# A change to a kernel

A Trainium2 kernel in raw Bass. Each change is traced through the code before it is run; then its result is given, and at the end why.

## The inputs

From the reference program:

~~~python
D_MODEL = 1024
BATCH = 1
SEQ = 256
DEPTH = 1
HEAD_DIM = 64
N_HEADS_MOBA = 8
N_HEADS_SB = 8
D_MOBA = N_HEADS_MOBA * HEAD_DIM
D_SB = N_HEADS_SB * HEAD_DIM
D_MIX = D_MOBA + D_SB
MOBA_BLOCK = 256
MOBA_TOPK = 3
MOBA_Q_CHUNK = 128
SB_Q_BLOCK = 128
REL_BUCKETS = 32
REL_MAX_DIST = 128
PEER_HEADS = 8
PEER_N_KEYS = 128
PEER_N_EXPERTS = PEER_N_KEYS * PEER_N_KEYS
PEER_D_KEY = 256
PEER_TOPK = 16
PEER_TOKEN_CHUNK = 128
PLE_DIM = 256
EPS = 1e-6
kernel_name = "hybrid_moba_stickbreak_peer_layer"
_drawn_inputs = setup_inputs
def setup_inputs(seed: int = 0) -> dict:
    key = jax.random.key(seed)
    ks = jax.random.split(key, 20)
    f = jnp.float32
    nrm = lambda k, shape, s: jax.random.normal(k, shape, f) * s
    gain = lambda k, shape: 1.0 + 0.05 * jax.random.normal(k, shape, f)
    return {
        "x": nrm(ks[0], (BATCH, SEQ, D_MODEL), 1.0),
        "p": nrm(ks[1], (DEPTH, BATCH, SEQ, PLE_DIM), 1.0),
        "rel_bias": nrm(ks[2], (REL_BUCKETS, N_HEADS_MOBA), 0.5),
        "attn_norm": gain(ks[3], (DEPTH, D_MODEL)),
        "w_in": nrm(ks[4], (DEPTH, D_MODEL, 3 * D_MIX), D_MODEL ** -0.5),
        "q_norm": gain(ks[5], (DEPTH, HEAD_DIM)),
        "k_norm": gain(ks[6], (DEPTH, HEAD_DIM)),
        "out_norm_moba": gain(ks[7], (DEPTH, D_MOBA)),
        "out_norm_sb": gain(ks[8], (DEPTH, D_SB)),
        "w_out": nrm(ks[9], (DEPTH, D_MIX, D_MODEL), D_MIX ** -0.5),
        "ffn_norm": gain(ks[10], (DEPTH, D_MODEL)),
        "peer_query": nrm(ks[11], (DEPTH, D_MODEL, PEER_HEADS, PEER_D_KEY), D_MODEL ** -0.5),
        "peer_sub_keys": nrm(ks[12], (DEPTH, 2, PEER_N_KEYS, PEER_D_KEY // 2), (PEER_D_KEY // 2) ** -0.5),
        "peer_u": nrm(ks[13], (DEPTH, PEER_N_EXPERTS, D_MODEL), D_MODEL ** -0.5),
        "peer_v": nrm(ks[14], (DEPTH, PEER_N_EXPERTS, D_MODEL), PEER_HEADS ** -0.5),
        "ple_norm": gain(ks[15], (DEPTH, D_MODEL)),
        "w_ple_gate": nrm(ks[16], (DEPTH, D_MODEL, D_MODEL), D_MODEL ** -0.5),
        "w_ple": nrm(ks[17], (DEPTH, PLE_DIM, D_MODEL), PLE_DIM ** -0.5),
    }
def setup_inputs(seed=0):
    import zlib
    import numpy as np
    out = dict(_drawn_inputs(seed))
    spreads = {}
    factors = {'ple_norm': 8.0}
    for name, (base, spread) in spreads.items():
        noise = np.random.default_rng([zlib.crc32(name.encode()), seed]).standard_normal(out[name].shape)
        drawn = base * np.exp(spread * noise) if base else spread * noise
        out[name] = __import__('jax').numpy.asarray(drawn.astype(out[name].dtype))
    for name, factor in factors.items():
        out[name] = (out[name] * factor).astype(out[name].dtype)
    return out
~~~

## The kernel

This version passes the check below. Parts that the changes do not touch are left out, as marked.

~~~python
from contextlib import ExitStack
import numpy as np
import concourse.bass as bass
from concourse import mybir
P = 128
SEQ = 256
D = 1024
DC = D // P
TT = SEQ // P
HD = 64
NH = 8
REL = 32
N_KEYS = 128
TOPK = 16
PH = 8
PG = 2 * PH
PLE = 256
EPS = 1e-6
SCALE = HD ** -0.5
# ... lines 20 to 34 stand in the diff
Q_M, K_M, Q_S, K_S, V_M, V_S = range(6)
OUT0, QUERY0, N_GROUPS = 6, 8, 12
def layer_program(nc, x, p_t, rel_bias, bucket_onehot, consts, gains, qk_gain, w_in, w_out, w_query,
                  subkeys_t, u_chunks, v_chunks, w_gate, w_ple, out):
    f32, f32r, u32 = mybir.dt.float32, mybir.dt.float32r, mybir.dt.uint32
    ALU, ACT, AX = mybir.AluOpType, mybir.ActivationFunctionType, mybir.AxisListType
    ctx = ExitStack()
    with ctx:
        base = (nc.sbuf_base + 63) // 64 * 64
        sizes = dict(h=2 * D, xt_hi=DC * SEQ, xt_lo=DC * SEQ, cst=5 * P, gains=4 * DC, qkg=32, stats=192)
# ... lines 45 to 48 left out
        ZONE = at
        BIG = ZONE + 4 * 13312
        assert BIG + 4 * P * SEQ <= nc.sbuf_usable_end
        def tile(name, shape, offset, dt=f32):
            return nc.alloc_sbuf_tensor_at(name, shape, dt, offset=offset)
        h = tile("h", [P, TT, D], where["h"])
        xt_hi = tile("xt_hi", [P, DC, SEQ], where["xt_hi"], f32r)
        xt_lo = tile("xt_lo", [P, DC, SEQ], where["xt_lo"], f32r)
# ... lines 57 to 60 left out
        ident, neg_tri, neg_ones, iota = cst[:, 0, :], cst[:, 1, :], cst[:, 2, :], cst[:, 3, :]
# ... lines 62 to 65 left out
        UP = BIG + 4 * 24576
        bias = tile("bias", [P, NH, SEQ], UP)
# ... lines 68 to 73 left out
        slots = tile("slots", [P, N_KEYS, SEQ], BIG)
        scores = tile("scores", [P, TT, PG, N_KEYS], UP + 4 * 4096)
        o = UP
        top_v = tile("top_v", [P, TT, PG, TOPK], ZONE + 4 * 6144)
        top_i = tile("top_i", [P, TT, PG, TOPK], ZONE + 4 * 6656, u32)
        rest = tile("rest", [P, 2, 256], ZONE + 4 * 5120)
        cand = tile("cand", [P, PH, PAIRS], o); o += 4 * PH * PAIRS
        best_v = tile("best_v", [P, TT, PH, TOPK], o); o += 4 * 256
        pos_u = tile("pos_u", [P, 3, PH * TOPK], o, u32); o += 4 * 384
        pos_f = tile("pos_f", [P, 3, PH * TOPK], o); o += 4 * 384
        pos_n = tile("pos_n", [P, PH * TOPK], o); o += 4 * 128
        pos_ab = tile("pos_ab", [P, 2, PH * TOPK], o); o += 4 * 256
        assert o <= UP + 4 * 4096
# ... lines 87 to 92 left out
        pt_raw = tile("pt_raw", [P, 2, SEQ], BIG + 4 * 20480)
        pt_lo = tile("pt_lo", [P, 2, SEQ], BIG + 4 * 20480, f32r)
        pt_hi = tile("pt_hi", [P, 2, SEQ], BIG + 4 * 20992, f32r)
        xs_end = tile("xs_end", [P, TT, D], BIG + 4 * 21504)
        sig = tile("sig", [P, TT, D], BIG + 4 * 24576)
        s0 = tile("s0", [P, NH, P], ZONE)
        s1 = tile("s1", [P, NH, SEQ], ZONE + 4 * 1024)
        square = tile("square", [P, 2 * NH, HD], ZONE)
        probs_t = tile("probs_t", [P, 4, 512], ZONE + 4 * 3072)
        sb_sp = tile("sb_sp", [P, 2, 1536], ZONE + 4 * 5120)
        sb_w = tile("sb_w", [P, 2, 1536], ZONE + 4 * 8192)
        qkt_m = tile("qkt_m", [P, 8, SEQ], ZONE + 4 * 11264)
        xs = tile("xs", [P, TT, D], ZONE + 4 * 5120)
        tab_in = tile("tab_in", [REL + 1, TAB + NH], ZONE + 4 * 8192)
        tab_out = tile("tab_out", [NH, TAB], ZONE + 4 * 9216)
# ... lines 108 to 115 stand in the diff
        o = ZONE + 4 * 11264
        pick_t = tile("pick_t", [P, 3, SEQ], o); o += 4 * 768
# ... lines 118 to 125 stand in the diff
        def end_t(tt, c):
            return bank[2 * tt + c // 4][:, P * (c % 4):P * (c % 4 + 1)]
        def out_bank(g, part, tt):
# ... lines 129 to 135 stand in the diff
            return ctx.enter_context(nc.semaphore(name))
        small_loaded, tab_loaded = sem("small_loaded"), sem("tab_loaded")
        x_loaded = [sem(f"x_loaded{tt}") for tt in range(TT)]
        tab_made, tab_copied = sem("tab_made"), sem("tab_copied")
        tab_stored, bias_loaded = sem("tab_stored"), sem("bias_loaded")
        flip_done, bias_ready = sem("flip_done"), sem("bias_ready")
        w_loaded = [sem("w_loaded0"), sem("w_loaded1")]
# ... lines 143 to 160 left out
        s_done, s_out = sem("s_done"), sem("s_out")
        t_loaded = [sem(f"t_loaded{q}") for q in range(RING)]
        t_hi_ready, t_lo_ready, t_lo_pool = sem("t_hi_ready"), sem("t_lo_ready"), sem("t_lo_pool")
        lanes_ready, ones_ready, late_used = sem("lanes_ready"), sem("ones_ready"), sem("late_used")
        table_row = sem("table_row")
        hid_done, gelu_done = sem("hid_done"), sem("gelu_done")
# ... lines 167 to 174 stand in the diff
        wg_hi_ready, wg_lo_ready = sem("wg_hi_ready"), sem("wg_lo_ready")
        ple_hi, ple_lo = sem("ple_hi"), sem("ple_lo")
        h2_ready, gate_done, sig_ready, y_ready, stored = (
            sem("h2_ready"), sem("gate_done"), sem("sig_ready"), sem("y_ready"), sem("stored"))
        end_t_done, end_hi_ready, end_lo_ready, end_rstd_ready = (sem("end_t_done"), sem("end_hi_ready"),
                                                                  sem("end_lo_ready"), sem("end_rstd_ready"))
        act_step, dve_step = sem("act_step"), sem("dve_step")
        block = ctx.enter_context(nc.Block())
        def u_lo(q, i):
            return t_lo_pool, RING * i + q + 1
# ... lines 185 to 203 left out
        def _(sp):
# ... lines 205 to 223 left out
            sp.dma_start(skew[:, :, :], bass.AP(table, 0, [[1, P], [TAB, NH], [1, SEQ]])).then_inc(bias_loaded, 16)
# ... lines 225 to 235 left out
            with sp.Fori(1, N_KEYS // RING) as i:
                for q in range(RING):
                    sp.wait_ge(hid_done, RING * i + q - RING + 1)
                    load_chunk(u_chunks, q, RING * i + q)
            for q in range(RING):
                sp.wait_ge(hid_done, N_KEYS - RING + q + 1)
# ... lines 242 to 252 left out
            sp.wait_ge(g_lo_ready, 32)
            v_loads(12, 20, True)
            sp.wait_ge(g_lo_ready, 72)
# ... lines 256 to 258 left out
            sp.wait_ge(g_lo_ready, 82)
# ... lines 260 to 266 left out
        def _(act):
            steps = [0]
            def link(ins):
                steps[0] += 1
                ins.then_inc(act_step, 1)
                act.wait_ge(act_step, steps[0])
            def split_group(n):
# ... lines 274 to 276 left out
                nc.scalar.activation(w_hi[:, n % 2, :, :], w_raw[:, n % 2, :, :], ACT.Copy).then_inc(w_hi_ready, 1)
# ... lines 278 to 280 left out
            def root(k, first, last):
                _, ms, rstd = norm_stats(k)
                nc.scalar.activation(rstd[:, first:last], ms[:, first:last], ACT.Sqrt).then_inc(root_ready, 1)
            def transposed_hi(k, b, nth):
                act.wait_ge(xt_done, 4 * k + nth + 1)
# ... lines 286 to 288 left out
            def out_of_psum(n):
                act.wait_ge(*used(n))
                b = 4 if n in (Q_M, Q_S) else 6
                for q in range(2):
                    if n in (Q_M, K_M):
                        dst = qk_nat[:, q, NH * n:NH * (n + 1), :].rearrange("p a b -> p (a b)")
                    else:
                        g = 4 * (n - Q_S) + 2 * q
                        dst = qkt_s[:, g:g + 2, :].rearrange("p a b -> p (a b)")
                    nc.scalar.copy(dst, bank[b + q][:, :]).then_inc(group_out, 1)
# ... lines 299 to 305 left out
            for n in range(2):
                for b in range(4):
                    act.wait_ge(quarter_loaded[4 * n + b], 16)
                    nc.scalar.activation(w_hi[:, n, 2 * b:2 * b + 2, :], w_raw[:, n, 2 * b:2 * b + 2, :],
                                         ACT.Copy).then_inc(quarter_hi, 1)
# ... lines 311 to 313 left out
            nc.scalar.copy(tab_out[:, :], bank[7][0:NH, 0:TAB]).then_inc(tab_copied, 1)
# ... lines 315 to 317 left out
            for b in range(4):
                act.wait_ge(flip_done, b + 1)
                nc.scalar.copy(bias[:, 2 * b:2 * b + 2, :].rearrange("p a b -> p (a b)"), bank[b][:, :]).then_inc(
# ... lines 321 to 325 left out
            for b in range(4):
                act.wait_ge(qkt_done, b + 1)
                nc.scalar.activation(qkt_m[:, 2 * b:2 * b + 2, :].rearrange("p a b -> p (a b)"), bank[b][:, :],
                                     ACT.Copy, scale=qkg[:, b // 2:b // 2 + 1]).then_inc(qkt_out, 1)
# ... lines 330 to 341 left out
            for e in range(2):
                nc.scalar.activation(sb_sp[:, e, :], sb_sp[:, e, :], ACT.Ln, bias=1.0).then_inc(z_softplus, 1)
# ... lines 344 to 346 left out
            for e in range(2):
                act.wait_ge(cum_done, e + 1)
                for b in range(3):
                    nc.scalar.activation(sb_w[:, e, 512 * b:512 * (b + 1)], bank[3 * e + b][:, :], ACT.Exp,
                                         scale=SCALE).then_inc(w_exp, 1)
            act.wait_ge(s_shifted, 1)
            nc.scalar.activation(s0[:, :, :], s0[:, :, :], ACT.Exp).then_inc(s_exp, 1)
            def weights_out(b):
# ... lines 355 to 357 left out
                nc.scalar.copy(probs_t[:, b % 4, :], bank[b][:, :]).then_inc(pt_out, 1)
# ... lines 359 to 364 left out
            for tt in range(TT):
                act.wait_ge(spv_done, tt + 1)
                nc.scalar.copy(o_nat[:, tt, 512:1024], bank[6 + tt][:, :]).then_inc(spv_out, 1)
# ... lines 368 to 383 left out
            for k in range(2):
                nc.scalar.activation(w_hi[:, 0, 4 * k:4 * k + 4, :], w_raw[:, 0, 4 * k:4 * k + 4, :],
                                     ACT.Copy).then_inc(w8_hi_ready, 1)
# ... lines 387 to 398 left out
            def query_part(n):
                act.wait_ge(*used(QUERY0 + n))
                for q in range(2):
                    g = 4 * n + 2 * q
                    nc.scalar.copy(query[:, g:g + 2, :].rearrange("p a b -> p (a b)"),
                                   bank[2 * (n % 2) + q][:, :]).then_inc(query_ready, 1)
            def scores_out(n):
                for tt in range(TT):
                    u = TT * n + tt
                    act.wait_ge(s_done, u + 1)
                    nc.scalar.copy(scores[:, tt, 4 * n:4 * n + 4, :].rearrange("p a b -> p (a b)"),
                                   bank[SCORE_BANKS[u]][:, :]).then_inc(s_out, 1)
# ... lines 411 to 417 left out
            def table_hi(q, count):
                act.wait_ge(t_loaded[q % RING], 16 * count)
                nc.scalar.activation(t_hi[:, q % RING, :], t_raw[:, q % RING, :], ACT.Copy).then_inc(t_hi_ready, 1)
            query_part(3)
            for n in range(LEAD):
                table_hi(n, 1)
            scores_out(2)
            scores_out(3)
            act.wait_ge(s_out, 8)
            nc.scalar.copy(lanes, iota).then_inc(lanes_ready, 1)
            def u_steps(first, last):
                with act.Fori(first // RING, last // RING) as i:
                    for q in range(RING):
                        table_hi(q + LEAD, i + 1 + (q + LEAD) // RING)
                        act.wait_ge(hid_done, RING * i + q + 1)
                        nc.scalar.activation(slots[:, bass.ds(RING * i + q, 1), :].rearrange("p o t -> p (o t)"),
                                             bank[4 + q][:, 0:SEQ], ACT.Gelu).then_inc(gelu_done, 1)
            nc.scalar.preload_act_table(ACT.Gelu)
            def u_gelu(q, i):
# ... lines 437 to 443 stand in the diff
                    act.wait_ge(gate_shifted, TT)
# ... lines 445 to 479 stand in the diff
                    if not first:
                        act.wait_ge(v_used, RING * i + q)
                    gated_hi((q + 1) % 2, RING * i + q + 1)
                if q + LEAD not in skip:
                    table_hi(q + LEAD, i + 1 + (q + LEAD) // RING + N_KEYS // RING)
            def gate_weights_hi(c):
                act.wait_ge(wg_loaded, 16 * DC)
                at = bass.ds(c, 1)
                nc.scalar.activation(wg_hi[:, at, :], wg_raw[:, at, :], ACT.Copy).then_inc(wg_hi_ready, 1)
            for q in range(RING):
                v_step(q, 0, first=(q == 0))
            def v_steps(first, last):
                with act.Fori(first, last) as i:
# ... lines 493 to 496 left out
            act.wait_ge(g_lo_ready, 84)
            for k in range(2):
                nc.scalar.activation(wp_hi[:, k, :], wp_raw[:, k, :], ACT.Copy).then_inc(ple_hi, 1)
                v_steps(23 + k, 24 + k)
            nc.scalar.activation(pt_hi[:, :, :], pt_raw[:, :, :], ACT.Copy).then_inc(ple_hi, 1)
            with act.Fori(25, N_KEYS // RING - 1) as i:
# ... lines 503 to 505 left out
            for q in range(RING):
                v_step(q, N_KEYS // RING - 1, skip=(RING, RING + 1))
                if q >= 2:
                    gate_weights_hi(DC - 4 + q)
            for tt in range(TT):
                for c in range(DC):
                    if c % 4 == 0:
                        act.wait_ge(end_t_done, 2 * tt + c // 4 + 1)
                    ins = nc.scalar.activation(xt_hi[:, c, P * tt:P * (tt + 1)], end_t(tt, c), ACT.Copy,
                                               scale=gain[:, 3, c:c + 1])
# ... lines 516 to 523 left out
            for u, (tt, d0, width, b) in enumerate(END_PARTS):
                act.wait_ge(gate_done, u + 1)
                nc.scalar.activation(sig[:, tt, d0:d0 + width], bank[b][:, 0:width],
                                     ACT.Sigmoid, scale=norm_stats(3)[2][:, tt:tt + 1]).then_inc(sig_ready, 1)
        @block.vector
        def _(dve):
            steps = [0]
            def link(ins):
                steps[0] += 1
                ins.then_inc(dve_step, 1)
                dve.wait_ge(dve_step, steps[0])
            def split_group(n):
                dve.wait_ge(w_hi_ready, split_count(n))
                nc.vector.tensor_tensor(w_lo[:, n % 2, :, :], w_raw[:, n % 2, :, :],
                                        w_hi[:, n % 2, :, :].bitcast(f32), ALU.subtract).then_inc(w_lo_ready, 1)
            def mean(k, count, first, last, n):
                ss, ms, _ = norm_stats(k)
                dve.wait_ge(squares_done, count)
                nc.vector.tensor_scalar(ms[:, first:last], ss[:, first:last], 1.0 / n, EPS, ALU.mult,
                                        ALU.add).then_inc(mean_ready, 1)
            def inverse(k, count, first, last):
                rstd = norm_stats(k)[2]
                dve.wait_ge(root_ready, count)
                return nc.vector.reciprocal(rstd[:, first:last], rstd[:, first:last])
            def scaled(k, tt):
                nc.vector.tensor_scalar(xs[:, tt, :], h[:, tt, :], norm_stats(k)[2][:, tt:tt + 1], None,
                                        ALU.mult).then_inc(xs_ready, 1)
            def transposed_lo(k, b, nth):
                dve.wait_ge(xt_hi_ready, 4 * k + nth + 1)
                for c in (2 * b, 2 * b + 1):
                    nc.vector.scalar_tensor_tensor(out=xt_lo[:, c, :], in0=xt_half(k, c), scalar=gain[:, k, c:c + 1],
                                                   in1=xt_hi[:, c, :].bitcast(f32), op0=ALU.mult,
                                                   op1=ALU.subtract).then_inc(xt_lo_ready, 1)
# ... lines 557 to 561 left out
            for n in range(2):
                for b in range(4):
                    dve.wait_ge(quarter_hi, 4 * n + b + 1)
                    nc.vector.tensor_tensor(w_lo[:, n, 2 * b:2 * b + 2, :], w_raw[:, n, 2 * b:2 * b + 2, :],
                                            w_hi[:, n, 2 * b:2 * b + 2, :].bitcast(f32),
                                            ALU.subtract).then_inc(quarter_lo, 1)
# ... lines 568 to 574 left out
            nc.vector.tensor_scalar(QSS, QSS, 1.0 / HD, EPS, ALU.mult, ALU.add).then_inc(qk_mean, 1)
            dve.wait_ge(qk_root, 1)
            link(nc.vector.reciprocal(QRSTD, QRSTD))
            for tt in range(TT):
                r = QRSTD[:, 16 * tt:16 * tt + 16].unsqueeze(2).to_broadcast([P, 2 * NH, HD])
                nc.vector.tensor_tensor(qk_nat[:, tt, :, :], qk_nat[:, tt, :, :], r, ALU.mult).then_inc(qk_normed, 1)
# ... lines 581 to 591 left out
            for e in range(2):
                dve.wait_ge(z_softplus, e + 1)
                nc.vector.tensor_tensor(sb_sp[:, e, :], sb_sp[:, e, :], sb_w[:, e, :], ALU.add).then_inc(sp_added, 1)
# ... lines 595 to 607 left out
            def shifted(r, s, mx, n):
                dve.wait_ge(qk_biased, r + 1)
                link(nc.vector.tensor_reduce(mx, s, AX.X, ALU.max))
                nc.vector.tensor_tensor(s, s, mx.unsqueeze(2).to_broadcast([P, mx.shape[1], n]),
                                        ALU.subtract).then_inc(s_shifted, 1)
# ... lines 613 to 623 left out
            for tt in range(TT):
                dve.wait_ge(pv_done, tt + 1)
                r = SUM[:, 8 * tt:8 * tt + 8].unsqueeze(2).to_broadcast([P, NH, HD])
                nc.vector.tensor_tensor(o_nat[:, tt, 0:512].rearrange("p (a b) -> p a b", a=NH),
                                        bank[tt][:, :].rearrange("p (a b) -> p a b", a=NH), r,
                                        ALU.mult).then_inc(pv_out, 1)
# ... lines 630 to 657 left out
            nc.vector.tensor_tensor(w_lo[:, 0, 0:4, :], w_raw[:, 0, 0:4, :], w_hi[:, 0, 0:4, :].bitcast(f32),
                                    ALU.subtract).then_inc(w8_lo_ready, 1)
# ... lines 660 to 670 left out
            def table_lo(q, count):
                dve.wait_ge(t_hi_ready, count)
                nc.vector.tensor_tensor(t_lo[:, q % RING, :], t_raw[:, q % RING, :],
                                        t_hi[:, q % RING, :].bitcast(f32), ALU.subtract).then_inc(t_lo_ready, 1)
            def top16(jobs):
# ... lines 676 to 688 left out
                first = each(lambda src, v, i, rest: nc.vector.max(v[:, 0:8], src))
# ... lines 690 to 692 left out
                last = after(second, lambda src, v, i, rest: nc.vector.max_index(i[:, 8:16], v[:, 8:16], rest))
                dve.wait_ge(dve_step, last[-1])
# ... lines 695 to 711 left out
            def positions(tt):
# ... lines 713 to 729 left out
                nc.vector.tensor_tensor(gate[:, tt, :, :], best_v[:, tt, :, :], top,
                                        ALU.subtract).then_inc(gate_shifted, 1)
            def picked(tt, q):
                number_of = lanes[:, 0:TOPK].unsqueeze(1).unsqueeze(1).to_broadcast([P, PH, TOPK, TOPK])
                place = pos_ab[:, q, :].rearrange("p (a b) -> p a b", a=PH).unsqueeze(3).to_broadcast(
                    [P, PH, TOPK, TOPK])
                number = top_f.rearrange("p (h two) k -> p h two k", two=2)[:, :, q, :].unsqueeze(2).to_broadcast(
                    [P, PH, TOPK, TOPK])
                def summed():
                    ins = nc.vector.tensor_reduce(pick[:, tt, q, :].rearrange("p (a b) -> p a b", a=PH),
                                                  hit[:, :, :, :], AX.X, ALU.add)
                    ins.then_inc(hit_used, 1)
                    dve.wait_ge(hit_used, 2 * tt + q + 1)
                return [lambda: link(nc.vector.tensor_tensor(hit[:, :, :, :], number_of, place, ALU.is_equal)),
                        lambda: link(nc.vector.tensor_tensor(hit[:, :, :, :], hit[:, :, :, :], number, ALU.mult)),
                        summed]
            def gates_of_picks():
                dve.wait_ge(gate_exp, 1)
                link(nc.vector.tensor_reduce(GSUM.rearrange("p (a b) -> p a b", a=TT), gate[:, :, :, :], AX.X,
                                             ALU.add))
                link(nc.vector.reciprocal(GSUM, GSUM))
                nc.vector.tensor_tensor(gate[:, :, :, :], gate[:, :, :, :],
                                        GSUM.rearrange("p (a b) -> p a b", a=TT).unsqueeze(3).to_broadcast(
                                            [P, TT, PH, TOPK]), ALU.mult).then_inc(picks_ready, 1)
            for n in range(4):
                for tt in range(TT):
                    dve.wait_ge(s_out, TT * n + tt + 1)
                    for g in (4 * n, 4 * n + 2):
                        halves(tt, g)
            dve.wait_ge(lanes_ready, 1)
            for tt in range(TT):
                pairs_of(tt)
                for hh in range(0, PH, 2):
                    best_of(tt, hh)
                positions(tt)
# ... lines 765 to 827 stand in the diff
                if q + LEAD not in skip:
                    table_lo(q + LEAD, N_KEYS + RING * i + q + LEAD + 1)
            def gate_weights_lo(c):
                dve.wait_ge(wg_hi_ready, c + 1)
                at = bass.ds(c, 1)
                nc.vector.tensor_tensor(wg_lo[:, at, :], wg_raw[:, at, :], wg_hi[:, at, :].bitcast(f32),
                                        ALU.subtract).then_inc(wg_lo_ready, 1)
            with dve.Fori(0, 25) as i:
                for q in range(RING):
                    v_step(q, i)
            with dve.Fori(25, N_KEYS // RING - 1) as i:
# ... lines 839 to 841 left out
            for q in range(RING):
                v_step(q, N_KEYS // RING - 1, skip=(RING, RING + 1))
                if q >= 2:
                    gate_weights_lo(DC - 4 + q)
            for tt in range(TT):
                if tt:
                    dve.wait_ge(v_used, N_KEYS)
                else:
                    dve.wait_ge(v_tile0_done, 1)
                for q in range(2):
                    nc.vector.tensor_tensor(h[:, tt, 512 * q:512 * q + 512], h[:, tt, 512 * q:512 * q + 512],
                                            bank[2 * tt + q][:, :], ALU.add).then_inc(h2_ready, 1)
            for tt in range(TT):
                for c in range(DC):
                    if c % 4 == 0:
                        dve.wait_ge(end_hi_ready, 2 * tt + c // 4 + 1)
                    t = slice(P * tt, P * (tt + 1))
# ... lines 859 to 866 left out
            for u, (tt, d0, width, b) in enumerate(END_PARTS):
# ... lines 868 to 871 left out
                nc.vector.tensor_tensor(h[:, tt, d], h[:, tt, d], sig[:, tt, d], ALU.add).then_inc(y_ready, 1)
        @block.gpsimd
        def _(pool):
# ... lines 875 to 890 left out
            nc.gpsimd.tensor_tensor(w_lo[:, 0, 4:8, :], w_raw[:, 0, 4:8, :], w_hi[:, 0, 4:8, :].bitcast(f32),
                                    ALU.subtract).then_inc(w8_lo_ready, 1)
            def table_lo(q, n):
                pool.wait_ge(t_hi_ready, n + 1)
                nc.gpsimd.tensor_tensor(t_lo[:, q, :], t_raw[:, q, :], t_hi[:, q, :].bitcast(f32),
                                        ALU.subtract).then_inc(t_lo_pool, 1)
# ... lines 897 to 902 left out
            nc.gpsimd.tensor_tensor(wp_lo[:, :, :], wp_raw[:, :, :], wp_hi[:, :, :].bitcast(f32),
                                    ALU.subtract).then_inc(ple_lo, 1)
            nc.gpsimd.tensor_tensor(pt_lo[:, :, :], pt_raw[:, :, :], pt_hi[:, :, :].bitcast(f32),
                                    ALU.subtract).then_inc(ple_lo, 1)
        @block.tensor
        def _(pe):
            mm = nc.tensor.matmul
            def transpose(src, tt, c, dst):
                return nc.tensor.transpose(dst, src[:, tt, P * c:P * (c + 1)], ident)
            def transposes(k, count):
                for tt in range(TT):
                    pe.wait_ge(xs_ready, count + tt + 1)
# ... lines 915 to 918 left out
            def three(dst, pairs, last=None):
                n = len(pairs)
                for c, ((ah, al), (bh, bl)) in enumerate(pairs):
                    mm(dst, ah, bh, start=(c == 0), stop=False)
                    mm(dst, ah, bl, start=False, stop=False)
                    ins = mm(dst, al, bh, start=False, stop=(c == n - 1))
                return ins
# ... lines 926 to 936 left out
            def columns_group(n, b):
                pe.wait_ge(*split(n))
                for q in range(4):
                    m = slice(P * q, P * (q + 1))
                    dst = half(b + q // 2, q % 2)
# ... lines 942 to 950 left out
            for c in range(DC):
                pe.wait_ge(xt_lo_ready, c + 1)
                pe.wait_ge(quarter_lo, c // 2 + 1)
                for tt in range(TT):
                    t, dst = slice(P * tt, P * (tt + 1)), bank[4 + tt][:, :]
# ... lines 956 to 961 left out
            mm(bank[7][0:NH, 0:TAB], tab_in[:, TAB:TAB + NH], tab_in[:, 0:TAB], start=True, stop=True).then_inc(
# ... lines 963 to 1032 left out
            for tt in range(TT):
                for hh in range(NH):
                    e, i = hh % 2, hh // 2
                    cols = slice(512 + HD * hh, 512 + HD * (hh + 1))
                    dst = bank[6 + tt][:, HD * hh:HD * (hh + 1)]
# ... lines 1038 to 1073 left out
            def projection(g, part, tt):
                pe.wait_ge(xt_lo_ready, DC + (4 if part else 8))
                t, k = slice(P * tt, P * (tt + 1)), (OUT0 + g) % 2
                three(bank[out_bank(g, part, tt)][:, :],
# ... lines 1078 to 1089 left out
            def key_scores(n):
# ... lines 1091 to 1093 left out
                for tt in range(TT):
                    t = slice(P * tt, P * (tt + 1))
                    for q in range(4):
                        g = 4 * n + q
                        ins = mm(bank[SCORE_BANKS[TT * n + tt]][:, P * q:P * (q + 1)], query[:, g, t],
                                 sk[:, g % 2, :], start=True, stop=True)
                    ins.then_inc(s_done, 1)
            for n in range(4):
                if n == 0:
                    pe.wait_ge(h1_ready, 4)
                if n >= 2:
                    pe.wait_ge(query_ready, 2 * (n - 1))
                columns_group(QUERY0 + n, 2 * (n % 2))
                if n:
                    key_scores(n - 1)
            key_scores(3)
            def hidden(q):
                three(bank[4 + q][:, 0:SEQ], [((t_hi[:, q, P * c:P * (c + 1)], t_lo[:, q, P * c:P * (c + 1)]),
                                               (xt_hi[:, c, :], xt_lo[:, c, :])) for c in range(DC)]
                      ).then_inc(hid_done, 1)
            for q in range(RING):
                pe.wait_ge(*u_lo(q, 0))
                pe.wait_ge(s_out, q + 1)
                hidden(q)
            def u_steps(first, last):
                with pe.Fori(first // RING, last // RING) as i:
                    for q in range(RING):
                        pe.wait_ge(*u_lo(q, i))
                        pe.wait_ge(gelu_done, RING * i + q - RING + 1)
                        hidden(q)
            u_steps(RING, PICKS_AT)
            pe.wait_ge(hit_used, 2 * TT)
            for q in range(2):
                for tt in range(TT):
                    ins = nc.tensor.transpose(bank[q][:, P * tt:P * (tt + 1)], pick[:, tt, q, :], ident)
                ins.then_inc(pick_t_done, 1)
            pe.wait_ge(picks_ready, 1)
            for tt in range(TT):
                ins = nc.tensor.transpose(bank[2][:, P * tt:P * (tt + 1)],
# ... lines 1133 to 1173 stand in the diff
                        dst = bank[2 * tt + w][:, :]
                        mm(dst, g_hi[:, q % 2, t], t_hi[:, q, d], start=first and q == 0, stop=False,
                           skip_group_check=True)
                        mm(dst, g_hi[:, q % 2, t], t_lo[:, q, d], start=False, stop=False, skip_group_check=True)
                        ins = mm(dst, g_lo[:, q % 2, t], t_hi[:, q, d], start=False, stop=True,
                                 skip_group_check=True)
                    if last and tt == 0:
                        ins.then_inc(v_tile0_done, 1)
                ins.then_inc(v_used, 1)
            pe.wait_ge(gated, SETS)
            for q in range(RING):
                expert_sum(q, 0, first=True)
            with pe.Fori(1, N_KEYS // RING - 1) as i:
                for q in range(RING):
                    expert_sum(q, i)
            for q in range(RING):
                expert_sum(q, N_KEYS // RING - 1, last=(q == RING - 1))
            pe.wait_ge(ple_lo, 2)
            for u in range(4):
                tt, q = u // 2, u % 2
                t, d = slice(P * tt, P * (tt + 1)), slice(512 * q, 512 * (q + 1))
                three(bank[4 + u][:, :], [((pt_hi[:, c, t], pt_lo[:, c, t]), (wp_hi[:, c, d], wp_lo[:, c, d]))
# ... lines 1196 to 1203 left out
            for u, (tt, d0, width, b) in enumerate(END_PARTS):
                t, d = slice(P * tt, P * (tt + 1)), slice(d0, d0 + width)
                dst = bank[b][:, 0:width]
# ... lines 1207 to 1267 left out
~~~

## The check

Each version is built for the chip and then run in the instruction-level simulator with its race detector on. The run must end, and the outputs must be finite and agree with the reference within bounds. A version can fail by a data race, a semaphore race, a deadlock, NaN or inf, wrong values, a read of memory that it has not written, or a refusal by the build. The simulator fills memory that was never written with NaN and refuses most reads of bytes that still belong to an earlier tile.

## Change 1, to the kernel above

~~~diff
--- before.py
+++ after.py
@@ -20,15 +20,18 @@
 GW = 512
 RING = 4
 LEAD = 2
-FIRST = 64
-EXP_AT = 44
-PICKS_AT = 48
+FIRST = 40
+EXP_AT = 32
+PICKS_AT = 36
 ONES = 4
+EARLY_ONES = 14
 BLOCKS = ((0, 1, 16), (1, 3, 8), (4, 4, 4), (8, 8, 1))
 PAIRS = sum(n * m for _, n, m in BLOCKS)
 assert all(b < m for a0, n, m in BLOCKS for a in range(a0, a0 + n) for b in range(16 // (a + 1)))
 SETS = SEQ // 4
-assert SETS == N_KEYS - FIRST
+PAIR = 2 * RING
+N_PAIRS = (N_KEYS - FIRST) // PAIR
+assert FIRST + PAIR * N_PAIRS == N_KEYS and 6 * (N_PAIRS - 1) < SETS <= 6 * N_PAIRS
 END_PARTS = ((0, 0, 512, 0), (0, 512, 512, 1), (1, 0, 512, 2), (1, 512, 256, 3), (1, 768, 256, 0))
 SCORE_BANKS = (4, 5, 6, 7, 0, 1, 2, 3)
 TAB = 384
@@ -108,8 +111,8 @@
         t_raw = tile("t_raw", [P, RING, D], ZONE)
         t_lo = tile("t_lo", [P, RING, D], ZONE, f32r)
         hit = tile("hit", [P, PH, TOPK, TOPK], ZONE + 4 * 4096)
-        hot_i = tile("hot_i", [P, 2, 4, P], ZONE + 4 * 4096)
-        hot_j = tile("hot_j", [P, 2, 4, P], ZONE + 4 * 5120)
+        hot_i = tile("hot_i", [P, 2, 4, P], ZONE + 4 * 4096, f32r)
+        hot_j = tile("hot_j", [P, 2, 4, 2, P], ZONE + 4 * 5120, f32r)
         g_hi = tile("g_hi", [P, 2, SEQ], ZONE + 4 * 6144, f32r)
         g_lo = tile("g_lo", [P, 2, SEQ], ZONE + 4 * 6656, f32r)
         t_hi = tile("t_hi", [P, RING, D], ZONE + 4 * 7168, f32r)
@@ -118,8 +121,15 @@
         sk = tile("sk", [P, 2, N_KEYS], o); o += 4 * 256
         pick = tile("pick", [P, TT, 2, P], o); o += 4 * 512
         gate = tile("gate", [P, TT, PH, TOPK], o); o += 4 * 256
+        ratio = tile("ratio", [P, SEQ], o); o += 4 * 256
         assert o <= BIG
-        bank = [ctx.enter_context(nc.psum_tensor(f"bank{b}", [P, 512], f32)) for b in range(8)]
+        low = tile("low", [P, 2, 4, P], ZONE + 4 * 12032)
+        gate_hi = tile("gate_hi", [P, SEQ], ZONE + 4 * 12032, f32r)
+        gate_lo = tile("gate_lo", [P, SEQ], ZONE + 4 * 12288)
+        pairs = [ctx.enter_context(nc.psum_tensor(f"pair{k}", [P, 4, 2, P], f32)) for k in range(2)]
+        bank = [pairs[b // 2][:, 2 * (b % 2):2 * (b % 2) + 2, :, :].rearrange("p a b c -> p (a b c)")
+                for b in range(4)] + [ctx.enter_context(nc.psum_tensor(f"bank{b}", [P, 512], f32))
+                                      for b in range(4, 8)]
         table = nc.dram_tensor("bias_table", (NH, TAB), f32, kind="Internal")
         def xt_half(k, c):
             return half(c // 2 + (4 if k == 2 else 0), c % 2)
@@ -129,7 +139,7 @@
             return [4, 6, 0, 2][2 * g + part] + tt
         def half(b, j):
             return bank[b][:, 256 * j:256 * (j + 1)]
-        lanes = bank[3][:, 0:P]
+        lanes = bank[4][:, SEQ:SEQ + P]
         top_f = bank[3][:, P:P + PG * TOPK].rearrange("p (g k) -> p g k", g=PG)
         pos_m = bank[1][:, :].rearrange("p (n k) -> p n k", n=4)
         def sem(name):
@@ -167,8 +177,8 @@
         hit_used = sem("hit_used")
         gate_shifted, gate_exp, picks_ready = sem("gate_shifted"), sem("gate_exp"), sem("picks_ready")
         pick_t_done, pick_t_out = sem("pick_t_done"), sem("pick_t_out")
-        hots_ready, gates_done, gated = sem("hots_ready"), sem("gates_done"), sem("gated")
-        g_hi_first, g_lo_first = sem("g_hi_first"), sem("g_lo_first")
+        hot_hi_ready, hots_ready, gates_done = sem("hot_hi_ready"), sem("hots_ready"), sem("gates_done")
+        low_out, summed, gated = sem("low_out"), sem("summed"), sem("gated")
         v_tile0_done = sem("v_tile0_done")
         g_hi_ready, g_lo_ready, v_used = sem("g_hi_ready"), sem("g_lo_ready"), sem("v_used")
         wg_loaded, wp_loaded = sem("wg_loaded"), sem("wp_loaded")
@@ -437,7 +447,18 @@
                 act.wait_ge(hid_done, RING * i + q + 1)
                 nc.scalar.activation(slots[:, bass.ds(RING * i + q, 1), :].rearrange("p o t -> p (o t)"),
                                      bank[4 + q][:, 0:SEQ], ACT.Gelu).then_inc(gelu_done, 1)
-            u_steps(0, EXP_AT)
+            def ones(nth):
+                late = slots[:, bass.ds(ONES * nth + FIRST, ONES), :]
+                nc.scalar.activation(late.rearrange("p n (a b) -> p (n a) b", b=P),
+                                     iota.unsqueeze(1).to_broadcast([P, 2 * ONES, P]), ACT.Relu, scale=0.0,
+                                     bias=1.0).then_inc(ones_ready, 1)
+            u_steps(0, RING)
+            with act.Fori(1, EXP_AT // RING) as i:
+                for q in range(RING):
+                    table_hi(q + LEAD, i + 1 + (q + LEAD) // RING)
+                    u_gelu(q, i)
+                    if q % 2:
+                        ones(2 * i + (q // 2 - 2))
             for q in range(RING):
                 table_hi(q + LEAD, EXP_AT // RING + 1 + (q + LEAD) // RING)
                 if q == 0:
@@ -445,35 +466,39 @@
                     nc.scalar.activation(gate[:, :, :, :], gate[:, :, :, :], ACT.Exp).then_inc(gate_exp, 1)
                     nc.scalar.preload_act_table(ACT.Gelu)
                 u_gelu(q, EXP_AT // RING)
-            act.wait_ge(hit_used, 2 * TT)
-            ones_end = EXP_AT + RING + (N_KEYS - FIRST) // ONES
-            with act.Fori((EXP_AT + RING) // RING, ones_end // RING) as i:
-                for q in range(RING):
-                    table_hi(q + LEAD, i + 1 + (q + LEAD) // RING)
-                    u_gelu(q, i)
-                    late = slots[:, bass.ds((i - (EXP_AT + RING) // RING) * (RING * ONES) + (FIRST + ONES * q), ONES), :]
-                    nc.scalar.activation(late.rearrange("p n (a b) -> p (n a) b", b=P),
-                                         iota.unsqueeze(1).to_broadcast([P, 2 * ONES, P]), ACT.Relu, scale=0.0,
-                                         bias=1.0).then_inc(ones_ready, 1)
-            if ones_end < FIRST:
-                u_steps(ones_end, FIRST)
-            def late_step(q, i):
-                table_hi(q + LEAD, i + 1 + (q + LEAD) // RING)
-                act.wait_ge(hid_done, RING * i + q + 1)
-                nc.scalar.activation(half(4 + q, 1), half(4 + q, 0), ACT.Gelu).then_inc(gelu_done, 1)
-            with act.Fori(FIRST // RING, N_KEYS // RING) as i:
-                for q in range(RING):
-                    late_step(q, i)
-            def gated_hi_of(tt, semaphore):
-                t = slice(P * tt, P * (tt + 1))
-                nc.scalar.activation(g_hi[:, 0, t], slots[:, 0, t], ACT.Copy).then_inc(semaphore, 1)
+            u_steps(EXP_AT + RING, FIRST)
+            def hots_low(s, k):
+                for q in range(4):
+                    act.wait_ge(hot_hi_ready, 4 * s + q + 1)
+                    ins = nc.scalar.activation(hot_j[:, k, q, 1, :], hot_j[:, k, q, 0, :].bitcast(f32), ACT.Copy,
+                                               scale=ratio[:, bass.ds(4 * s + q, 1)])
+                ins.then_inc(hots_ready, 1)
+            def late_step(q, j, last=False):
+                n, s = PAIR * j + FIRST + q, 6 * j + 3 * (q // RING) + q % RING
+                if not (last and q == PAIR - 1):
+                    table_hi(q + LEAD, 2 * j + FIRST // RING + 1 + (q + LEAD) // RING)
+                else:
+                    act.wait_ge(gated, SETS)
+                    act.wait_ge(late_used, 1)
+                    gated_hi(0, 0)
+                    table_hi(q + LEAD, 2 * j + FIRST // RING + 1 + (q + LEAD) // RING)
+                act.wait_ge(hid_done, n + 1)
+                nc.scalar.activation(half(4 + q % RING, 0), half(4 + q % RING, 0), ACT.Gelu).then_inc(gelu_done, 1)
+                if q % RING < 3 and not (last and s >= SETS):
+                    k = (3 * (q // RING) + q % RING) % 2
+                    act.wait_ge(gates_done, s + 1)
+                    nc.scalar.copy(low[:, k, :, :], pairs[k][:, :, 1, :]).then_inc(low_out, 1)
+                    if not (last and s + 1 >= SETS):
+                        hots_low(s + 1, 1 - k)
             def gated_hi(k, n):
                 src = slots[:, bass.ds(n, 1), :].rearrange("p o t -> p (o t)")
                 nc.scalar.activation(g_hi[:, k, :], src, ACT.Copy).then_inc(g_hi_ready, 1)
-            act.wait_ge(gated, SETS // 2)
-            gated_hi_of(0, g_hi_first)
-            act.wait_ge(gated, SETS)
-            gated_hi_of(1, g_hi_ready)
+            hots_low(0, 0)
+            with act.Fori(0, N_PAIRS - 1) as j:
+                for q in range(PAIR):
+                    late_step(q, j)
+            for q in range(PAIR):
+                late_step(q, N_PAIRS - 1, last=True)
             act.wait_ge(late_used, N_KEYS - FIRST)
             def v_step(q, i, skip=(), first=False):
                 if q + 1 not in skip:
@@ -765,63 +790,71 @@
                 for q in range(2):
                     for step in picked(tt, q):
                         step()
+            for n in range(FIRST + ONES * EARLY_ONES, N_KEYS, 8):
+                ins = nc.vector.memset(slots[:, n:n + 8, :], 1.0)
+            link(ins)
             gates_of_picks()
             for q in range(3):
                 dve.wait_ge(pick_t_done, q + 1)
                 nc.vector.tensor_copy(pick_t[:, q, :], half(q, 0)).then_inc(pick_t_out, 1)
+            dve.wait_ge(pick_t_out, 3)
+            link(nc.vector.tensor_copy(gate_hi[:, :], pick_t[:, 2, :]))
+            nc.vector.tensor_scalar(ratio[:, :], gate_hi[:, :].bitcast(f32), 1e-30, None, ALU.max)
+            link(nc.vector.tensor_tensor(gate_lo[:, :], pick_t[:, 2, :], gate_hi[:, :].bitcast(f32), ALU.subtract))
+            link(nc.vector.reciprocal(ratio[:, :], ratio[:, :]))
+            link(nc.vector.tensor_tensor(ratio[:, :], ratio[:, :], gate_lo[:, :], ALU.mult))
             def one_hots(k, s):
                 chosen = pick_t[:, 0, bass.ds(4 * s, 4)].unsqueeze(2).to_broadcast([P, 4, P])
                 nc.vector.tensor_tensor(hot_i[:, k, :, :], lanes.unsqueeze(1).to_broadcast([P, 4, P]), chosen,
                                         ALU.is_equal)
                 for q in range(4):
                     t = 4 * s + q
-                    ins = nc.vector.tensor_scalar(hot_j[:, k, q, :], lanes, pick_t[:, 1, bass.ds(t, 1)],
-                                                  pick_t[:, 2, bass.ds(t, 1)], ALU.is_equal, ALU.mult)
-                ins.then_inc(hots_ready, 1)
-            def gated_set(b, s):
-                dve.wait_ge(gates_done, s + 1)
+                    nc.vector.tensor_scalar(hot_j[:, k, q, 0, :], lanes, pick_t[:, 1, bass.ds(t, 1)],
+                                            pick_t[:, 2, bass.ds(t, 1)], ALU.is_equal,
+                                            ALU.mult).then_inc(hot_hi_ready, 1)
+            def gated_set(k, s):
+                dve.wait_ge(low_out, s + 1)
+                nc.vector.tensor_tensor(pairs[k][:, :, 0, :], pairs[k][:, :, 0, :], low[:, k, :, :],
+                                        ALU.add).then_inc(summed, 1)
+                dve.wait_ge(summed, s + 1)
                 dst = slots[:, :, bass.ds(4 * s, 4)]
-                nc.vector.tensor_tensor(dst, dst, bank[b][:, :].rearrange("p (t j) -> p j t", t=4),
+                nc.vector.tensor_tensor(dst, dst, pairs[k][:, :, 0, :].rearrange("p t j -> p j t"),
                                         ALU.mult).then_inc(gated, 1)
-            def late_gelu(q, n, count):
+            def late_gelu(q, n):
                 dve.wait_ge(gelu_done, n + 1)
-                dve.wait_ge(gated, count)
                 dst = slots[:, bass.ds(n, 1), :].rearrange("p o t -> p (o t)")
-                nc.vector.tensor_tensor(dst, dst, half(4 + q, 1), ALU.mult).then_inc(late_used, 1)
-            def late_step(q, i, nth=2):
-                n = RING * i + q
-                s = n - FIRST
-                one_hots(q % 2, s)
-                if nth == 1:
-                    dve.wait_ge(gelu_done, FIRST)
-                    dve.wait_ge(ones_ready, (N_KEYS - FIRST) // ONES)
-                if nth:
-                    if nth > 1:
-                        dve.wait_ge(late_used, s - 1)
-                    gated_set((q - 1) % 2, s - 1)
-                    late_gelu((q - 1) % RING, n - 1, s)
-            def gated_lo_of(tt, semaphore):
-                t = slice(P * tt, P * (tt + 1))
-                nc.vector.tensor_tensor(g_lo[:, 0, t], slots[:, 0, t], g_hi[:, 0, t].bitcast(f32),
-                                        ALU.subtract).then_inc(semaphore, 1)
-            dve.wait_ge(pick_t_out, 3)
-            for q in range(RING):
-                late_step(q, FIRST // RING, q)
-            with dve.Fori(FIRST // RING + 1, N_KEYS // RING) as i:
-                for q in range(RING):
-                    late_step(q, i)
-            dve.wait_ge(late_used, N_KEYS - FIRST - 1)
-            gated_set((SETS - 1) % 2, SETS - 1)
-            dve.wait_ge(g_hi_first, 1)
-            gated_lo_of(0, g_lo_first)
-            late_gelu(RING - 1, N_KEYS - 1, SETS)
-            dve.wait_ge(g_hi_ready, 1)
-            gated_lo_of(1, g_lo_ready)
+                nc.vector.tensor_tensor(dst, dst, half(4 + q, 0), ALU.mult).then_inc(late_used, 1)
+            def late_step(q, j, first=False, last=False):
+                m, s = PAIR * j + q, 6 * j + 3 * (q // RING) + q % RING
+                k = (3 * (q // RING) + q % RING) % 2
+                has = q % RING < 3 and not (last and s >= SETS)
+                if not (first and q == 0):
+                    dve.wait_ge(late_used, m)
+                if has:
+                    gated_set(k, s)
+                    dve.wait_ge(gated, s + 1)
+                late_gelu(q % RING, m + FIRST)
+                if has and not (last and s + 2 >= SETS):
+                    dve.wait_ge(gates_done, s + 1)
+                    one_hots(k, s + 2)
+            for k in range(2):
+                one_hots(k, k)
+            dve.wait_ge(gelu_done, FIRST)
+            dve.wait_ge(ones_ready, EARLY_ONES)
+            for q in range(PAIR):
+                late_step(q, 0, first=True)
+            with dve.Fori(1, N_PAIRS - 1) as j:
+                for q in range(PAIR):
+                    late_step(q, j)
+            for q in range(PAIR - 1):
+                late_step(q, N_PAIRS - 1, last=True)
             def gated_lo(k, n):
                 dve.wait_ge(g_hi_ready, n + 1)
                 src = slots[:, bass.ds(n, 1), :].rearrange("p o t -> p (o t)")
                 nc.vector.tensor_tensor(g_lo[:, k, :], src, g_hi[:, k, :].bitcast(f32),
                                         ALU.subtract).then_inc(g_lo_ready, 1)
+            gated_lo(0, 0)
+            late_step(PAIR - 1, N_PAIRS - 1, last=True)
             def v_step(q, i, skip=()):
                 if q + 1 not in skip:
                     gated_lo((q + 1) % 2, RING * i + q + 1)
@@ -1133,41 +1166,39 @@
                                           gate[:, tt, :, :].rearrange("p a b -> p (a b)"), ident)
             ins.then_inc(pick_t_done, 1)
             u_steps(PICKS_AT, FIRST)
-            def gates(k, b, count):
-                pe.wait_ge(hots_ready, count)
+            def gates(k, s):
+                pe.wait_ge(hots_ready, s + 1)
                 for q in range(4):
-                    ins = mm(bank[b][:, P * q:P * (q + 1)], hot_i[:, k, q, :], hot_j[:, k, q, :], start=True,
-                             stop=True)
+                    ins = mm(pairs[k][:, q, :, :].rearrange("p a b -> p (a b)"), hot_i[:, k, q, :],
+                             hot_j[:, k, q, :, :].rearrange("p a b -> p (a b)"), start=True, stop=True)
                 ins.then_inc(gates_done, 1)
-            def late_step(q, i, first=False):
-                n = RING * i + q
-                s = n - FIRST
-                pe.wait_ge(*u_lo(q, i))
-                if first:
-                    pe.wait_ge(gelu_done, n - RING + 1)
+            def late_step(q, j, first=False, last=False):
+                m, s = PAIR * j + q, 6 * j + 3 * (q // RING) + q % RING
+                k = (3 * (q // RING) + q % RING) % 2
+                pe.wait_ge(*u_lo(q, 2 * j + FIRST // RING))
+                if first and q < RING:
+                    pe.wait_ge(gelu_done, m + FIRST - RING + 1)
                 else:
-                    pe.wait_ge(late_used, s - RING + 1)
-                hidden(q)
-                if not (first and q < 2):
-                    pe.wait_ge(gated, s - 1)
-                gates(q % 2, q % 2, s + 1)
-            for q in range(RING):
-                late_step(q, FIRST // RING, True)
-            with pe.Fori(FIRST // RING + 1, N_KEYS // RING) as i:
-                for q in range(RING):
-                    late_step(q, i)
+                    pe.wait_ge(late_used, m - RING + 1)
+                hidden(q % RING)
+                if q % RING < 3 and not (last and s >= SETS):
+                    if not (first and s < 2):
+                        pe.wait_ge(gated, s - 1)
+                    gates(k, s)
+            for q in range(PAIR):
+                late_step(q, 0, first=True)
+            with pe.Fori(1, N_PAIRS - 1) as j:
+                for q in range(PAIR):
+                    late_step(q, j)
+            for q in range(PAIR):
+                late_step(q, N_PAIRS - 1, last=True)
             def expert_sum(q, i, first=False, last=False):
                 if first and q < LEAD:
                     pe.wait_ge(*u_lo(q, N_KEYS // RING))
                 else:
                     pe.wait_ge(t_lo_ready, RING * i + q - LEAD + 1)
-                if first and q == 0:
-                    pe.wait_ge(g_lo_first, 1)
-                else:
-                    pe.wait_ge(g_lo_ready, RING * i + q + 1)
+                pe.wait_ge(g_lo_ready, RING * i + q + 1)
                 for tt in range(TT):
-                    if first and q == 0 and tt:
-                        pe.wait_ge(g_lo_ready, 1)
                     t = slice(P * tt, P * (tt + 1))
                     for w in range(2):
                         d = slice(512 * w, 512 * (w + 1))
~~~

### Trace

1. Hunks in order.
   - Constants: FIRST 40, EXP_AT 32, PICKS_AT 36, EARLY_ONES 14, PAIR 8, N_PAIRS 11.
   - `hot_i` and `hot_j` become f32r, and `hot_j` doubles.
   - New SBUF tiles are `ratio`, `low`, `gate_hi` and `gate_lo`. Banks 0 to 3 become views of two 2-bank `pairs`.
   - `lanes` moves from bank 3 to columns 256:384 of bank 4.
   - Semaphores: `g_hi_first` and `g_lo_first` go; `hot_hi_ready`, `low_out` and `summed` come.
   - ACT: early `ones`, `hots_low`, in-place late Gelu, `low` copies.
   - DVE: `memset` of late slots, the ratio, `one_hots`, a two-part `gated_set`, a new late loop.
   - PE: `gates` into pairs, a new late loop, a plain `g_lo_ready` wait in `expert_sum`.

2. Constants. 40 + 8·11 = 128, and 60 < 64 <= 66, so both asserts hold. Since 6j is even, k equals s % 2. In the last pair (j = 10) q = 0, 1, 2 give s = 60, 61, 62 and q = 4 gives 63. q = 5 and 6 give 64 and 65, which `s >= SETS` skips. All 64 sets run once.

3. Space, in floats from ZONE. `pick_t` ends at 12032, `sk` 12288, `pick` 12800, `gate` 13056, `ratio` 13312, which is exactly BIG, so `o <= BIG` holds. `low` covers 12032 to 13056, over `sk`, `pick` and `gate`. Is one of them still live? `gate_hi` and `gate_lo` are written after `dve.wait_ge(pick_t_done, q + 1)` reached 3, so PE has read `pick` and `gate`, and key scores ended before that. ACT writes `low` only after `gates_done`, which follows `hots_ready`, `hot_hi_ready` and the linked ratio operations. The overlays hold.

4. `hot_j` covers 5120 to 7168, over `g_hi` (6144) and `g_lo` (6656). Can `g_hi` land on a live `hot_j`? `act.wait_ge(gated, SETS)` precedes `gated_hi(0, 0)`, and each `gated` follows its set's matmuls, so PE is finished with it. `hit` (4096 to 6144) was drained by the `hit_used` waits. Closed.

5. Ones. ACT runs i = 1..7 with nth = 2i-2 and 2i-1, so 0..13, rows 40 to 95. DVE fills 96, 104, 112 and 120, eight rows each. Row 96 is exactly UP, where `cand`, `best_v`, `pos_ab` and `scores` live. The memset comes after the last `hit_used` wait on the engine that uses them, and it is linked. What else lay in rows 40 to 95 is in left-out lines. `ones_ready` is awaited at 14, its total.

6. Late loop, does it deadlock? First trip: DVE issues `one_hots` for 0 and 1, so `hot_hi_ready` is 8. ACT's `hots_low(0, 0)` needs 1 to 4 and raises `hots_ready` to 1. PE runs hidden 40, then `gates(0, 0)`. ACT applies Gelu to 40, waits for `gates_done` 1, copies `low`, and makes `hots_low(1, 1)`. DVE waits for `low_out` 1, sums, multiplies, takes `late_gelu`, then makes hots 2. PE's s = 1 needs `hots_ready` 2, already given.
   - Middle trip, j = 5, q = 4: m = 44, s = 33, k = 1. PE waits for `late_used` 41 and `gated` 32, both from earlier DVE steps.
   - Last: s = 63. ACT makes no hots 64, and DVE stops at `s + 2 >= SETS`. At q = 7 ACT needs `gated` 64, given at DVE's q = 4; then `gated_hi` feeds DVE's `gated_lo(0, 0)` before DVE needs Gelu 127.
   No cycle appears.

7. Reuse of pairs and hots. PE overwrites `pairs[k]` for s only after `gated` s-1, which covers set s-2. DVE overwrites `hot_*[k]` with s+2 after `gates_done` s+1. ACT writes `hot_j[1-k]` low after `gates_done` s+1, which is past set s-1. ACT's read of `pairs[k]` ends before DVE starts, by `low_out`. PE is meanwhile in the other pair, hence in different banks. Ordered at bank level.

8. Operands. A DVE instruction may take one PSUM tensor: `gated_set` uses a pair with SBUF `low`, then slots with a pair; `one_hots` uses `lanes` with SBUF `pick_t`. Each `gates` output is 256 fp32 at a multiple of 256, inside one bank. ACT and DVE write fp32 to PSUM.

9. Values. `hot_j` hi is the rounded gate at the chosen j and zero elsewhere; times gate_lo/gate_hi it gives the low part. The 1e-30 floor keeps the reciprocal finite. The sum restores the gate.

10. `lanes = bank[4][:, SEQ:SEQ + P]`. Who else uses bank 4? PE's `hidden(0)` writes `bank[4 + q][:, 0:SEQ]`, and ACT's Gelu reads it every fourth step. Bytes are disjoint: 0:256 against 256:384. A `start` matmul clears bits over the bank and leaves unwritten data, so the values in `lanes` survive; the Gelu is now in place in half 0.
   But the Trainium skill's PSUM page says two different engines in one bank and quadrant at once collide even at disjoint columns, with wrong data and an error. An order is therefore needed per bank.

11. Is there one? ACT writes `lanes` after `act.wait_ge(s_out, 8)`. PE's first `hidden(0)` waits only for `u_lo(0, 0)` and `s_out` 1, so nothing puts it before or after ACT's write.
   Next, `picked` on DVE reads `lanes` in `number_of`, after `lanes_ready`. PE meanwhile runs `u_steps(RING, PICKS_AT)`, where `hidden(0)` for n = 4, 8, .., 32 waits on `u_lo` and `gelu_done`, neither of which DVE's read raises. `hit_used` is awaited only after that loop. ACT's Gelu on bank 4 is likewise unordered with the read.
   In the late loop `one_hots(k, s + 2)` reads bank 4 four or five times per set. At m = 4, PE's `hidden(0)` needs `late_used` 1, while DVE issues `one_hots(0, 2)` after its step-0 `late_used`. PE waits for those hots at its own m = 2, but the later `one_hots(1, 3)` can meet `hidden(0)` there.

12. Did bank 3 have this exposure? The old `lanes` shared bank 3 with `top_f`, and no printed PE work touches bank 3 between `s_out` 8 and `expert_sum`. Elsewhere the printed code hands over by whole banks: `end_hi_ready` per four chunks, `v_tile0_done` for banks 0 and 1. So the move opens a new overlap.

13. Weighing. Loop counts, overlays, arithmetic and semaphore chains close as printed. What remains open is bank 4: ACT's write and DVE's reads of `lanes` beside PE's `hidden(0)` with no wait between them, first at the `lanes` copy. The bytes are disjoint, so a detector that compares bytes only would let it through and the numbers would come out right; one that counts bank conflicts reports it. The forecast is a data race by PSUM bank conflict.

Verdict before the run: it fails with a data race (chance of passing: 40 in 100).

### Result

The version failed with a data race.

~~~text
PsumBankConflict: PSUM bank conflict (core 0): Activation WRITE(bank4) and the earlier PE WRITE(bank4) both use PSUM bank 4, partitions 0-31, and nothing orders them: the earlier instruction is PE instruction #1099 and engine Activation is only synchronized with PE instructions through #1079.
Prior Instruction I-4302 :  PE Matmult out=[dt.float32@bank4_set:[[512, 128], [1, 256]]] in=[dt.float32r@xt_lo_51_set+1536:[[2048, 128], [1, 256]], dt.float32r@t_hi_105_set+768:[[4096, 128], [1, 128]]] start_tensor_calc=False stop_tensor_calc=False tile_size=(128, 128) tile_position=(0, 0) 
Current Instruction I-642 : ACT TensorCopy wait:S[s_out]>=8 out=[dt.float32@bank4_set+256:[[512, 128], [1, 128]]] in=[dt.float32@cst_52_set+384:[[640, 128], [1, 128]]]  update:S[lanes_ready]++1
~~~

## Trying a fix

Steps 10 and 11 found it: Activation I-642, `nc.scalar.copy(lanes, iota)`, writes bank 4 at +256 beside PE I-4302 of `hidden(0)`; #1099 lies past #1079. The late loop uses banks 0 to 7, so `lanes` moves to SBUF: `iota` already holds its values.

~~~diff
--- before.py
+++ after.py
@@ -140,5 +140,5 @@
         def half(b, j):
             return bank[b][:, 256 * j:256 * (j + 1)]
-        lanes = bank[4][:, SEQ:SEQ + P]
+        lanes = iota
         top_f = bank[3][:, P:P + PG * TOPK].rearrange("p (g k) -> p g k", g=PG)
         pos_m = bank[1][:, :].rearrange("p (n k) -> p n k", n=4)
@@ -435,5 +435,4 @@
             scores_out(3)
             act.wait_ge(s_out, 8)
-            nc.scalar.copy(lanes, iota).then_inc(lanes_ready, 1)
             def u_steps(first, last):
                 with act.Fori(first // RING, last // RING) as i:
@@ -782,5 +781,4 @@
                     for g in (4 * n, 4 * n + 2):
                         halves(tt, g)
-            dve.wait_ge(lanes_ready, 1)
             for tt in range(TT):
                 pairs_of(tt)
~~~

No access to `lanes` touches PSUM any more, so both the copy and every read in `picked` and `one_hots` leave bank 4. The constants are only read, and DVE's wait for `s_out` 8 carries the order that `lanes_ready` gave. No space is added. The risk is a left-out user of `lanes_ready`, or a second fault: early `ones` over a live tile in rows 40 to 95. The printed chains close, so passing is more likely. Chance of passing: 82 in 100.

The patched version passed the check.

With `lanes = iota` the simulator reported no bank conflict and no other race; the patched version was not run on a chip. The patch cures the fault and adds no wait. It gives up the PSUM home of `lanes`: the `tensor_tensor` compares in `one_hots` and `picked` now take both inputs from SBUF. `lanes_ready` stays declared with no printed use. The three edits were tested only together.

## Why change 1 failed

The rule is the Trainium skill's, from its PSUM page: accesses by two engines to one bank and quadrant need an order even where the columns are disjoint. In the earlier kernel `lanes` lay in bank 3, which `hidden` never used, and `s_out` 8 had drained the last key scores there.

A chip could give wrong values, if the two met in time: the same page says that a colliding ScalarE write is mostly dropped (not run here).

The trace in hindsight. Steps 10 and 11 decided it: the bank rule, and the missing wait between ACT's copy and PE's first `hidden(0)`. Step 11 leaves its count of reads open: `one_hots` reads `lanes` five times per set, once for `hot_i` and four times for `hot_j`. The result settles step 13's doubt whether the detector counts banks: it does. It does not test the later pairs of step 11, `picked` and `one_hots` beside `hidden(0)`; the patched version has neither, since `lanes` is in SBUF. Step 5 left open what lay in rows 40 to 95, in left-out lines; the passing run reported no fault there.

To carry over. When a long-lived constant moves into spare columns of a PSUM bank, list every engine that touches that bank during its life and find an order for each pair of accesses by two engines to one quadrant: disjoint columns do not help, because two engines collide by bank and quadrant. Where a pair has no order, add a wait, use a bank that no other engine touches in that time, or read the constant from SBUF.
